# A change to a kernel

A Trainium2 kernel in raw Bass. Each change is traced through the code before it is run; then its result is given, and at the end why.

## The inputs

From the reference program:

~~~python
D_MODEL = 1024
BATCH = 1
SEQ = 1024
DEPTH = 2
DEC_BATCH = 8
DEC_SEQ = 4
PAST_LEN = 2048
PAGE_SIZE = 128
N_A_LAYERS = DEPTH // 2
N_B_LAYERS = DEPTH - N_A_LAYERS
SSM_GROUP = 16
SSM_GROUPS = D_MODEL // SSM_GROUP
SSM_STATE = 64
DT_MIN = 1e-3
DT_MAX = 1e-1
HEAD_DIM = 64
HEADS_PER_BRANCH = D_MODEL // HEAD_DIM
KV_HEADS_PER_BRANCH = 4
Q_PER_KV = HEADS_PER_BRANCH // KV_HEADS_PER_BRANCH
BRANCHES = ((128, 1), (512, 4), (2048, 16))
N_BRANCH = len(BRANCHES)
Q_WIDTH = N_BRANCH * HEADS_PER_BRANCH * HEAD_DIM
KV_WIDTH = N_BRANCH * 2 * KV_HEADS_PER_BRANCH * HEAD_DIM
ATTN_OUT = HEADS_PER_BRANCH * HEAD_DIM
D_FF = 4 * D_MODEL
ROPE_THETA = 10000.0
NORM_EPS = 1e-6
MAX_Q_BLOCK = 128
kernel_name = "yoco_s5_dilated_swa_decode_step"
~~~

The reference program's inputs, by name, type and shape:

~~~text
x_prompt: float32 [1, 1024, 1024]
x_sample: float32 [8, 4, 1024]
cache_kv_w128: float32 [8, 128, 2, 4, 64]
cache_kv_w512: float32 [8, 512, 2, 4, 64]
cache_kv_w2048: float32 [8, 2048, 2, 4, 64]
state_ssm_re: float32 [1, 8, 64, 64]
state_ssm_im: float32 [1, 8, 64, 64]
norm_mix: float32 [2, 1024]
norm_ffn: float32 [2, 1024]
ssm_a_re: float32 [1, 64, 64]
ssm_a_im: float32 [1, 64, 64]
ssm_log_dt: float32 [1, 64]
ssm_b_re: float32 [1, 64, 64, 16]
ssm_b_im: float32 [1, 64, 64, 16]
ssm_c_re: float32 [1, 64, 16, 64]
ssm_c_im: float32 [1, 64, 16, 64]
ssm_d: float32 [1, 1024]
w_glu: float32 [1, 1024, 2048]
kv_norm: float32 [1024]
w_kv: float32 [1024, 1536]
w_q: float32 [1, 1024, 3072]
w_o: float32 [1, 1024, 1024]
w_up: float32 [2, 1024, 4096]
w_down: float32 [2, 4096, 1024]
final_norm: float32 [1024]
~~~

## The kernel

This version passes the check below. Parts that the changes do not touch are left out, as marked.

~~~python
import concourse.bass as bass
from concourse import mybir
from contextlib import ExitStack
F32 = mybir.dt.float32
F32R = mybir.dt.float32r
ACT = mybir.ActivationFunctionType
ALU = mybir.AluOpType
AX = mybir.AxisListType
D = 1024
SEQ = 1024
NS, TS = 8, 4
NSMP = NS * TS
NT = SEQ + NSMP
KT = D // 128
TG, TW = 3, NT // 3
G, PST, GC = 64, 64, 16
NQ = G // 2
L = 8
NCH = SEQ // L
UC = NCH + NS
# ... lines 21 to 28 left out
RS_AT = H_AT + KT * NT * 4
TMP_AT = RS_AT + NT * 4
SMALL_AT = TMP_AT + 2 * NT * 4
XH_AT = SMALL_AT + 4096
XL_AT = XH_AT + KT * NT * 4
HIDH_AT = XL_AT + KT * NT * 4
# ... lines 35 to 44 left out
class Chain:
    def __init__(self, eng, sem, n=0):
        self.eng, self.sem, self.n = eng, sem, n
    def __call__(self, ins):
        self.n += 1
        ins.then_inc(self.sem, 1)
        self.eng.wait_ge(self.sem, self.n)
# ... lines 52 to 56 left out
class Mem:
# ... lines 58 to 61 left out
        self.ps = ctx.enter_context(nc.psum_tensor("PS", [128, 8, 512], F32))
        self.h = self.at("H", [128, KT, NT], F32, H_AT)
        self.rs = self.at("RS", [128, NT], F32, RS_AT)
        self.tmp = self.at("TMP", [128, 2, NT], F32, TMP_AT)
# ... lines 66 to 69 left out
        self.xh = self.at("XH", [128, KT, NT], F32R, XH_AT)
        self.xl = self.at("XL", [128, KT, NT], F32R, XL_AT)
# ... lines 72 to 76 left out
    def at(self, name, shape, dt, offset):
        return self.nc.alloc_sbuf_tensor_at(name, shape, dt, offset=self.base + offset)
    def dram(self, name, shape):
        return self.nc.dram_tensor(name, shape, F32).ap()
class Ahead:
    def __init__(self, nc, m, sig, loads, gain=None):
# ... lines 83 to 86 left out
        for slot, dst, src in self.loads:
            sp.dma_start(dst, src).then_inc(self.w_in[slot], 16)
    def hi(self, act):
        for s in range(2):
            act.wait_ge(self.w_in[s], self.per_slot)
            raw, wh = self.m.raw[:, s, :], self.m.wh[:, s, :]
            if self.gain is None:
                self.nc.scalar.activation(wh, raw, ACT.Copy).then_inc(self.w_hi, 1)
                continue
            for k in range(KT):
                c = slice(256 * k, 256 * k + 256)
                ins = self.nc.scalar.activation(wh[:, c], raw[:, c], ACT.Copy, scale=self.m.gain[:, self.gain, k:k + 1])
            ins.then_inc(self.w_hi, 1)
    def lo(self, dve):
        for s in range(2):
            dve.wait_ge(self.w_hi, s + 1)
            raw, wh, wl = self.m.raw[:, s, :], self.m.wh[:, s, :], self.m.wl[:, s, :]
            if self.gain is None:
                self.nc.vector.tensor_tensor(wl, raw, f32(wh), ALU.subtract).then_inc(self.w_lo, 1)
                continue
            for k in range(KT):
                c = slice(256 * k, 256 * k + 256)
                ins = self.nc.vector.scalar_tensor_tensor(out=wl[:, c], in0=raw[:, c], scalar=self.m.gain[:, self.gain, k:k + 1],
                                                          in1=f32(wh[:, c]), op0=ALU.mult, op1=ALU.subtract)
            ins.then_inc(self.w_lo, 1)
G_MIX0, G_MIX1, G_FFN0, G_FFN1, G_KV, G_FIN, G_SKIP = range(7)
def f32(ap):
    return ap.bitcast(F32)
def load_phase(nc, m, a):
    with ExitStack() as ctx:
        sig = Signals(m, "load")
# ... lines 118 to 121 left out
        block = ctx.enter_context(nc.Block())
# ... lines 123 to 125 left out
        def _(sp):
            xp = a["x_prompt"][0].rearrange("(t p) d -> p t d", p=128)
            sp.dma_start(m.ident[:], a["c_ident"]).then_inc(c_in, 16)
            for i in range(2):
                sp.dma_start(xt[:, 4 * i:4 * i + 4, :], xp[:, 4 * i:4 * i + 4, :]).then_inc(x_in[i], 16)
            sp.dma_start(xt[0:NSMP, 8, :], a["x_sample"].rearrange("n t d -> (n t) d")).then_inc(x_in[2], 16)
        @block.scalar
        def _(act):
            for i, (name, n) in enumerate((("norm_mix", 16), ("norm_ffn", 16))):
                act.dma_start(rows[16 * i:16 * i + 16, :], a[name].rearrange("l (k p) -> (l k) p", p=128)).then_inc(c_in, 16)
            act.dma_start(rows[32:40, :], a["kv_norm"].rearrange("(k p) -> k p", p=128)).then_inc(c_in, 16)
            act.dma_start(rows[40:48, :], a["final_norm"].rearrange("(k p) -> k p", p=128)).then_inc(c_in, 16)
            act.dma_start(rows[48:56, :], a["ssm_d"].rearrange("l (k p) -> (l k) p", p=128)).then_inc(c_in, 16)
            for u in range(1, 18, 2):
                t, half = u // 2, u % 2
                act.wait_ge(turned, u + 1)
                n = nrow(t)
                nc.scalar.activation(m.h[:, 4 * half:4 * half + 4, 128 * t:128 * t + n],
                                     m.ps[:, u % 8, :].rearrange("p (k c) -> p k c", k=4)[:, :, 0:n],
                                     ACT.Copy).then_inc(kept_odd, 1)
# ... lines 146 to 176 left out
def norm_steps(nc, m, ahead=None):
    if m.norm_signals is None:
        sig = Signals(m, "norm")
        m.norm_signals = [sig(n) for n in ("squared", "sq_hi", "sq_lo", "summed", "mean", "root", "rs_step")]
    squared, sq_hi, sq_lo, summed, mean, root, rs_step = m.norm_signals
    now = m.norms
    at = KT * now
# ... lines 184 to 220 left out
        step = Chain(dve, rs_step, 4 * now)
# ... lines 222 to 228 left out
        sig = Signals(m, "split")
        m.split_signals = [sig(n) for n in ("scaled", "x_hi", "x_lo")]
    scaled, x_hi, x_lo = m.split_signals
    at = KT * m.splits
# ... lines 233 to 262 left out
def product(nc, m, bank, wh, wl, xh, xl, kn, sem, ready=None):
# ... lines 264 to 279 left out
def mlp_phase(nc, m, phase, gain, w_up, w_down):
# ... lines 281 to 283 left out
    with ExitStack() as ctx:
        sig = Signals(m, phase)
        ahead = Ahead(nc, m, sig, [(j, m.raw[:, j, :].rearrange("p (k n) -> p k n", k=KT),
# ... lines 287 to 290 left out
        block = ctx.enter_context(nc.Block())
        USED = (2, 4, 8, 12)
        def load(sp, c, j):
            raw = m.raw[:, j % 2, :]
            if j < 2:
                src = up_v[:, :, bass.ds(c * 512 + 256 * j, 256)]
                dst = raw.rearrange("p (k n) -> p k n", k=KT)
            else:
                src = down_v[:, bass.ds(c * 4, 4), 512 * (j - 2):512 * (j - 1)]
# ... lines 300 to 302 left out
        def _(sp):
            ahead.load(sp)
            def body(c):
                for j in range(4):
                    if isinstance(c, int) and c == NC_ - 1 and j >= 2:
                        continue
                    sp.wait_ge(w_lo, 4 * c + j + 1)
                    load(sp, c + (j + 2) // 4, (j + 2) % 4)
            peeled(sp, NC_, body)
# ... lines 312 to 405 left out
def mix_blocks(w, b, gated):
    wv = w.rearrange("(k p) n -> p k n", p=128)
# ... lines 408 to 411 left out
    sig = Signals(m, phase)
# ... lines 413 to 415 left out
def mix_product_phase(nc, m, phase, w, gated, ahead):
    NB = KT if gated else KT // 2
    with ExitStack() as ctx:
        sig = Signals(m, phase)
# ... lines 420 to 424 left out
        block = ctx.enter_context(nc.Block())
# ... lines 426 to 429 left out
        def last(c):
# ... lines 431 to 438 left out
        def _(sp):
            def body(c):
                for s in range(2):
                    if not last(c):
                        sp.wait_ge(w_lo, 2 * c + s + 1)
                        load(sp, 2 * c + s + 2, s)
            loop(sp, body)
        @block.scalar
        def _(act):
            def split_hi(b2, s):
                act.wait_ge(w_in[s], per_load * b2 + per_load)
                nc.scalar.activation(m.wh[:, s, :], m.raw[:, s, :], ACT.Copy).then_inc(w_hi, 1)
            def body(c):
                for s in range(2):
                    if gated:
# ... lines 454 to 456 left out
                        nc.scalar.activation(cols3(m.tmp[:, 0, :]), banks(m, 0), ACT.Sigmoid).then_inc(gate, 1)
# ... lines 458 to 462 left out
        def _(dve):
            def split_lo(n, s):
                dve.wait_ge(w_hi, n + 1)
                nc.vector.tensor_tensor(m.wl[:, s, :], m.raw[:, s, :], f32(m.wh[:, s, :]),
                                        ALU.subtract).then_inc(w_lo, 1)
            def body(c):
                for s in range(2):
                    if gated:
# ... lines 471 to 478 left out
                        nc.vector.tensor_tensor(hv, hv, m.tmp[:, 1, :], ALU.add).then_inc(added, 1)
                    else:
                        for i in range(2):
                            dve.wait_ge(done, 4 * c + 2 * s + i + 1)
                            hv = m.h[:, bass.ds(4 * c + 2 * s + i, 1), :].rearrange("p a (t n) -> p (a t) n", t=TG)
                            nc.vector.tensor_tensor(hv, banks(m, i), hv, ALU.add).then_inc(added, 1)
# ... lines 485 to 488 left out
        def _(pe):
            def body(c):
                first = isinstance(c, int) and c == 0
                for s in range(2):
                    pe.wait_ge(w_lo, 2 * c + s + 1)
                    wh, wl = m.wh[:, s, :], m.wl[:, s, :]
                    for i in range(2):
# ... lines 496 to 501 left out
                                pe.wait_ge(gated_out, 2 * c + s)
                        o = 128 * i
                        product(nc, m, 3 * i, lambda k: wh[:, 256 * k + o:256 * k + o + 128],
                                lambda k: wl[:, 256 * k + o:256 * k + o + 128], m.xh, m.xl, KT, done)
# ... lines 506 to 519 stand in the diff
PI_MAX = 3.1415925
class S5Mem:
# ... lines 522 to 528 stand in the diff
        self.ups = at("UPS", [128, 2, L, UC], F32, STG_AT)
        self.et = at("ET", [128, 4, 2, L, GC], F32, STG_AT)
        self.ksb = at("KSB", [32, 2, 8, 128], F32, STG_AT)
# ... lines 532 to 541 stand in the diff
        self.ldt = at("LDT", [NQ, 2], F32, XS_AT + 13824)
        self.h0r = at("H0R", [128, 2, 2, 128], F32, XS_AT + 13888)
        self.scr = at("SCR", [128, 32, NQ], F32, XS_AT + 15936)
        self.bblk = at("BBLK", [128, NQ, 2, 32], F32, TMP_AT)
        self.ud = m.dram("U_SCRATCH", (D, L, UC))
        self.yd = m.dram("Y_SCRATCH", (D, L, UC))
# ... lines 548 to 550 left out
def by_step(ap):
    return ap.rearrange("p (n t) -> p t n", t=TS)
def s5_norm_phase(nc, m, s, a):
# ... lines 554 to 560 stand in the diff
            pe_part(pe)
        @block.scalar
        def _(act):
            act_part(act)
        @block.vector
        def _(dve):
            nc.vector.memset(s.ups[:, :, 0:TS, NCH:UC], 0.0)
# ... lines 568 to 574 stand in the diff
                nc.vector.scalar_tensor_tensor(out=s.ups[:, k % 2, TS:L, NCH:UC], in0=by_step(m.h[:, k, SEQ:NT]),
                                               scalar=g, in1=by_step(m.rs[:, SEQ:NT]), op0=ALU.mult,
                                               op1=ALU.mult).then_inc(u_made, 1)
        @block.sync
# ... lines 579 to 592 stand in the diff
                pool.dma_start(s.braw[:, i], a["ssm_b_" + n][0].rearrange("(q r) p c -> (r p) q c", r=2)).then_inc(p_in, 16)
                cv = a["ssm_c_" + n][0].rearrange("(b g) c p -> (g c) b p", g=8)
                for r in range(2):
                    pool.dma_start(s.cst[:, i, :, r, :], cv).then_inc(p_in, 16)
                pool.dma_start(s.arow[:, i, :], a["ssm_a_" + n][0].rearrange("(q r) p -> q (r p)", r=2)).then_inc(p_in, 16)
                hv = a["state_ssm_" + n][0].rearrange("n (q r) p -> (n q) (r p)", r=2)
                for j in range(2):
# ... lines 600 to 619 stand in the diff
            shape = list(v.shape)
            shape[axis] = n
            return v.to_broadcast(shape)
        @block.tensor
        def _(pe):
# ... lines 625 to 630 left out
            mm.then_inc(par_t, 1)
            for i in range(2):
                for b in range(8):
# ... lines 634 to 639 stand in the diff
                    pe.wait_ge(e_kept, ch)
                for q in range(4):
                    for i in range(2):
# ... lines 643 to 657 stand in the diff
                    if b >= 2 and half == 0:
                        pe.wait_ge(k_kept, b - 1)
                    for j in range(4):
                        q = 8 * b + 4 * half + j
                        for i in range(2):
                            mm = nc.tensor.matmul(ps[0:32, 4 + 2 * (b % 2) + half, 128 * j:128 * j + 128], s.bblk[:, q, i, :],
# ... lines 664 to 669 stand in the diff
            for q in range(NQ):
                if q >= 4:
                    pe.wait_ge(y_kept0 if q % 2 == 0 else y_kept1, (q - 4) // 2 + 1)
                for r in range(2):
                    bank = 2 * (q % 4) + r
                    half = slice(64 * r, 64 * r + 64)
# ... lines 676 to 685 stand in the diff
            pe.wait_ge(y_kept1, 16)
            for i in range(2):
                nc.tensor.transpose(ps[0:NQ, 0, 128 * i:128 * i + 128], xfin[:, i, :], m.ident[:])
# ... lines 689 to 691 left out
            mm.then_inc(st_t, 1)
        @block.scalar
        def _(act):
            act.wait_ge(step_v, 1)
            nc.scalar.activation(S(3), S(2), ACT.Exp).then_inc(act_v, 1)
            act.wait_ge(step_v, 2)
            nc.scalar.activation(S(5), S(4), ACT.Exp).then_inc(act_v, 1)
# ... lines 699 to 714 stand in the diff
                    act.wait_ge(k_out, 16 * (b - 1))
                nc.scalar.activation(s.ksb[:, b % 2].rearrange("p q n -> p (q n)"),
                                     ps[0:32, 4 + 2 * (b % 2):6 + 2 * (b % 2), :].rearrange("p b n -> p (b n)"),
                                     ACT.Copy).then_inc(k_kept, 1)
            for q in range(1, NQ, 2):
                act.wait_ge(y_done, q + 1)
                nc.scalar.activation(s.u2[:, 2 * q:2 * q + 2, :], ps[:, 2 * (q % 4):2 * (q % 4) + 2, 0:UC],
                                     ACT.Copy).then_inc(y_kept1, 1)
        @block.vector
        def _(dve):
            nc.vector.tensor_copy(s.arow[:, 2, :].rearrange("q (r p) -> q r p", r=2), bc(s.ldt[:], 2, PST)).then_inc(dt_row, 1)
# ... lines 726 to 737 left out
            src = S(6)
            for part in PI_PARTS:
                step(nc.vector.scalar_tensor_tensor(out=S(7), in0=S(10), scalar=-part, in1=src, op0=ALU.mult, op1=ALU.add))
                src = S(7)
# ... lines 742 to 755 left out
            step(nc.vector.tensor_tensor(S(13), S(13), S(14), ALU.add))
            step(nc.vector.tensor_tensor(S(13), S(13), S(12), ALU.mult))
            step(nc.vector.tensor_tensor(S(14), li, ar, ALU.mult))
# ... lines 759 to 766 stand in the diff
            for i, (x, y, op) in enumerate(((0, 1, ALU.subtract), (1, 0, ALU.add))):
                nc.vector.tensor_tensor(qa, s.braw[:, x], zr, ALU.mult)
                step(nc.vector.tensor_tensor(qb, s.braw[:, y], zi, ALU.mult))
                step(nc.vector.tensor_tensor(s.bb[:, i], qa, qb, op))
            for r in range(2):
                half = slice(64 * r, 64 * r + 64)
                last = nc.vector.tensor_copy(s.bblk[half, :, :, 16 * r:16 * r + 16], s.bb[half].rearrange("p i q c -> p q i c"))
# ... lines 774 to 782 left out
            dve.wait_ge(par_t, 2)
            for i in range(2):
                for r in range(2):
# ... lines 786 to 792 stand in the diff
                    dve.wait_ge(et_turned, ch)
                pwr = [bc(s.pw[:, i, 7::-1, qs].rearrange("p t q -> p q t"), 3, GC) for i in range(2)]
                bv = [bc(s.bb[:, i, qs, :], 2, L) for i in range(2)]
                for i, (x, y, op) in enumerate(((0, 1, ALU.subtract), (1, 0, ALU.add))):
                    nc.vector.tensor_tensor(v3(pa, 4, L, GC), pwr[0], bv[x], ALU.mult)
                    step(nc.vector.tensor_tensor(v3(pb, 4, L, GC), pwr[1], bv[y], ALU.mult))
                    ins = nc.vector.tensor_tensor(s.et[:, :, i], v3(pa, 4, L, GC), v3(pb, 4, L, GC), op)
                    if i == 0:
# ... lines 801 to 836 stand in the diff
                last = nc.vector.tensor_tensor(sv[j], s.h0[:, x], lam4[y], ALU.mult)
            step(last)
            step(nc.vector.tensor_tensor(sv[0], sv[0], sv[1], ALU.subtract))
            step(nc.vector.tensor_tensor(sv[2], sv[2], sv[3], ALU.add))
            nc.vector.tensor_tensor(s.sx[:, 0], s.sx[:, 0], sv[0], ALU.add)
            nc.vector.tensor_tensor(s.sx[:, 1], s.sx[:, 1], sv[2], ALU.add).then_inc(scanned, 1)
            for q in range(0, NQ, 2):
                dve.wait_ge(y_done, q + 1)
                nc.vector.tensor_copy(s.u2[:, 2 * q:2 * q + 2, :], ps[:, 2 * (q % 4):2 * (q % 4) + 2, 0:UC]).then_inc(y_kept0, 1)
# ... lines 846 to 898 stand in the diff
                                               in1=s.yp[:, k].rearrange("p t j -> p j t"),
                                               op0=ALU.mult, op1=ALU.add)
                nc.vector.scalar_tensor_tensor(out=t[:, SEQ:NT].rearrange("p (n t) -> p n t", t=TS),
                                               in0=t[:, SEQ:NT].rearrange("p (n t) -> p n t", t=TS), scalar=d,
# ... lines 903 to 927 stand in the diff
        at = m.at
        self.ssb = at("SSB", [128, 3, 4, 256], F32, H_AT)
        self.raw2 = at("RAW2", [128, 2048], F32, H_AT)
# ... lines 931 to 943 left out
        self.qs = at("QS", [128, 3, 8, NSMP], F32, TOP_AT + 3840)
# ... lines 945 to 976 left out
    act_part, pe_part, dve_part, _ = norm_split(nc, m, None, ahead)
    with ExitStack() as ctx:
        spilled = Signals(m, "at")("spilled")
        block = ctx.enter_context(nc.Block())
        @block.sync
        def _(sp):
            ahead.load(sp)
            sp.dma_start(s.hd, m.h[:]).then_inc(spilled, 16)
            sp.wait_ge(spilled, 16)
        @block.tensor
        def _(pe):
            pe_part(pe)
        @block.scalar
        def _(act):
            act_part(act)
        @block.vector
        def _(dve):
            dve_part(dve)
def attention_phase(nc, m, s, a, outs, ahead):
    ps = m.ps
# ... lines 997 to 1008 left out
    with ExitStack() as ctx:
        sig = Signals(m, "at")
# ... lines 1011 to 1013 left out
        scores, maxed, ttr, expd, p_turned, p_kept0, p_kept1, pv, o_kept = (sig(n) for n in (
            "scores", "maxed", "ttr", "expd", "p_turned", "p_kept0", "p_kept1", "pv", "o_kept"))
        k_st, o_st, v_st, vs_st = [sig("k_st0"), sig("k_st1")], [sig(f"o_st{i}") for i in range(RO)], sig("v_st"), sig("vs_st")
        block = ctx.enter_context(nc.Block())
# ... lines 1018 to 1023 left out
        def _(pool):
            pool.dma_start(s.mask[:], a["c_mask"]).then_inc(mask_in, 16)
            for w in range(18):
# ... lines 1027 to 1038 left out
                src = wkv[:, :, 512 * b + 256 * h:512 * b + 256 * h + 256] if st == 0 else \
# ... lines 1040 to 1074 left out
        def _(act):
            def split_hi(w):
# ... lines 1077 to 1081 left out
                for k in range(KT):
                    ins = nc.scalar.activation(wh[:, k, :], raw_view(w)[:, k, :], ACT.Copy, scale=m.gain[:, g, k:k + 1])
                ins.then_inc(w_hi, 1)
            def keep_turned(b, st, t):
                p = PJ * b + 9 * st + t
                act.wait_ge(turn, p + 1)
                src = ps[:, 4 + p % 2, :]
# ... lines 1089 to 1097 left out
            def exps(u, b, t, gl):
# ... lines 1099 to 1102 left out
                for r in range(4):
                    c = 4 * gl + r
                    ins = nc.scalar.activation(s.p[:, u % 2, r, 0:w], s.ssb[:, u % 3, r, 0:w], ACT.Exp, scale=0.125,
# ... lines 1106 to 1139 left out
        def _(dve):
            count = [0]
            def split_lo(w):
# ... lines 1143 to 1145 left out
                for k in range(KT):
                    ins = nc.vector.scalar_tensor_tensor(out=wl[:, k, :], in0=raw_view(w)[:, k, :], scalar=m.gain[:, g, k:k + 1],
# ... lines 1148 to 1307 left out
def sample_phase(nc, m, s, a):
    ps = m.ps
    with ExitStack() as ctx:
        sig = Signals(m, "sm")
# ... lines 1312 to 1314 left out
        p_turned, kept_p, pv, out_kept = (sig(n) for n in ("p_turned", "kept_p", "pv", "out_kept"))
# ... lines 1316 to 1323 left out
        block = ctx.enter_context(nc.Block())
# ... lines 1325 to 1371 left out
        def _(dve):
            nc.vector.memset(qb[:], 0.0).then_inc(qb_zero, 1)
            dve.wait_ge(qb_zero, 1)
            for pair in range(2):
                for kl in range(2):
                    for r in range(2):
                        h0 = 8 * pair + 4 * kl + r
                        q0 = 4 * pair + 2 * kl
                        for b in range(3):
                            ins = nc.vector.tensor_copy(qb[64 * kl:64 * kl + 64, b, pair, :, h0:h0 + 3:2],
# ... lines 1382 to 1398 left out
            for pair in range(2):
                for kl in range(2):
                    for r in range(2):
                        h0 = 4 * pair + 2 * kl
                        src = pv_v[64 * kl:64 * kl + 64, pair, :, 4 * kl + r:4 * kl + r + 3:2]
# ... lines 1404 to 1467 left out
def combine_phase(nc, m, s, ahead):
    ps = m.ps
    with ExitStack() as ctx:
        sig = Signals(m, "co")
        o_in, h_in, step_s, ex, exd, summed, turned, x_hi, x_lo = (sig(n) for n in (
# ... lines 1473 to 1477 left out
        block = ctx.enter_context(nc.Block())
# ... lines 1479 to 1493 left out
        def _(act):
            for t in range(NTT):
                act.wait_ge(ex, t + 1)
                nc.scalar.activation(cc[:, t % 2, 5:8, :], cc[:, t % 2, 2:5, :], ACT.Exp).then_inc(exd, 1)
                act.wait_ge(turned, t + 1)
                b = 2 * (t % 2)
                nc.scalar.activation(m.xh[:, :, 128 * t:128 * t + 128], ps[:, b:b + 2, :].rearrange("p b (k n) -> p (b k) n", k=4),
                                     ACT.Copy).then_inc(x_hi, 1)
                if t == NTT - 2:
                    ahead.hi(act)
            nc.scalar.activation(m.xh[:, :, SEQ:NT], s.at_s[:], ACT.Copy).then_inc(x_hi, 1)
# ... lines 1505 to 1536 left out
        def _(pe):
            for t in range(NTT):
                pe.wait_ge(summed, t + 1)
                if t >= 2:
                    pe.wait_ge(x_lo, t - 1)
                for k in range(KT):
                    mm = nc.tensor.transpose(ps[:, 2 * (t % 2) + k // 4, 128 * (k % 4):128 * (k % 4) + 128],
                                             o3[:, t % 2, 0, 128 * k:128 * k + 128], m.ident[:])
                mm.then_inc(turned, 1)
def final_phase(nc, m, outs):
    ps = m.ps
    with ExitStack() as ctx:
        sig = Signals(m, "fin")
        act_part, pe_part, dve_part, _ = norm_steps(nc, m)
        scaled, turned, kept0, kept1 = (sig(n) for n in ("scaled", "turned", "kept0", "kept1"))
        y_out = [sig("y_out0"), sig("y_out1")]
        yf = m.at("YF", [128, KT, NT], F32, XH_AT)
        yr = m.at("YR", [128, 2, D], F32, XL_AT)
        block = ctx.enter_context(nc.Block())
# ... lines 1556 to 1558 left out
        def _(pe):
            pe_part(pe)
            pe.wait_ge(scaled, KT)
            for t in range(9):
                n = rows(t)
                if t >= 2:
                    pe.wait_ge(kept0, t - 1)
                    pe.wait_ge(kept1, t - 1)
                for k in range(KT):
                    mm = nc.tensor.transpose(ps[0:n, 4 + 2 * (t % 2) + k // 4, 128 * (k % 4):128 * (k % 4) + 128],
                                             yf[:, k, 128 * t:128 * t + n], m.ident[:])
                mm.then_inc(turned, 1)
        @block.scalar
        def _(act):
            act_part(act)
            for t in range(9):
                n = rows(t)
                act.wait_ge(turned, t + 1)
                if t >= 2:
                    act.wait_ge(y_out[t % 2], 16 * (t // 2))
                nc.scalar.activation(yr[0:n, t % 2, 0:512], ps[0:n, 4 + 2 * (t % 2), :], ACT.Copy).then_inc(kept0, 1)
        @block.vector
        def _(dve):
            dve_part(dve)
            for k in range(KT):
                nc.vector.scalar_tensor_tensor(out=yf[:, k, :], in0=m.h[:, k, :], scalar=m.gain[:, G_FIN, k:k + 1],
                                               in1=m.rs[:], op0=ALU.mult, op1=ALU.mult).then_inc(scaled, 1)
            for t in range(9):
                n = rows(t)
                dve.wait_ge(turned, t + 1)
                if t >= 2:
                    dve.wait_ge(y_out[t % 2], 16 * (t // 2))
                nc.vector.tensor_copy(yr[0:n, t % 2, 512:1024], ps[0:n, 5 + 2 * (t % 2), :]).then_inc(kept1, 1)
        @block.sync
        def _(sp):
            for t in range(9):
                n = rows(t)
                sp.wait_ge(kept0, t + 1)
                sp.wait_ge(kept1, t + 1)
                dst = outs[0][0, 128 * t:128 * t + 128, :] if t < NTT else outs[1].rearrange("n t d -> (n t) d")
                sp.dma_start(dst, yr[0:n, t % 2, :]).then_inc(y_out[t % 2], 16)
            sp.wait_ge(y_out[0], 16 * 5)
            sp.wait_ge(y_out[1], 16 * 4)
def program(nc, a, outs):
    with ExitStack() as ctx:
# ... lines 1604 to 1611 stand in the diff
        mlp_phase(nc, m, "mlp0", G_FFN0, a["w_up"][0], a["w_down"][0])
        kv = attention_ahead(nc, m, a)
        attention_norm_phase(nc, m, at, kv)
# ... lines 1615 to 1621 left out
_SHAPES = [(1, SEQ, D), (NS, TS, D)] + [(1, min(w, SEQ), 2, NKV, HD) for w, _ in BR] + [(NS, TS, 2, NKV, HD)] * 3 \
    + [(1, 1, G, PST)] * 2 + [(1, NS, G, PST)] * 2
def _constants(np):
# ... lines 1625 to 1628 left out
    for b, (_, dil) in enumerate(BR):
# ... lines 1630 to 1647 left out
    nn, tt = np.arange(32) // TS, np.arange(32) % TS
# ... lines 1649 to 1657 left out
def kernel(**inputs):
# ... lines 1659 to 1665 left out
    outs = [nc.dram_tensor(f"out_{i}", s, F32, kind="ExternalOutput").ap() for i, s in enumerate(_SHAPES)]
# ... lines 1667 to 1669 left out
~~~

## The check

Each version is built for the chip and then run in the instruction-level simulator with its race detector on. The run must end, and the outputs must be finite and agree with the reference within bounds. A version can fail by a data race, a semaphore race, a deadlock, NaN or inf, wrong values, a read of memory that it has not written, or a refusal by the build. The simulator fills memory that was never written with NaN and refuses most reads of bytes that still belong to an earlier tile.

## Change 1, to the kernel above

~~~diff
--- before.py
+++ after.py
@@ -506,14 +506,15 @@
             loop(pe, body)
 U2_AT = XH_AT
 XS_AT = U2_AT + G * UC * 4
-T_AT = XS_AT + (NCH + 1) * 2 * NQ * 4
+T_AT = XS_AT + UC * 2 * NQ * 4
 W_AT = T_AT + G * 128 * 4
 STG_AT = W_AT + NQ * 2 * 144 * 4
 PW_AT = STG_AT + 2 * L * UC * 4
 CRI_AT = PW_AT + 2 * 9 * NQ * 4
 BB_AT = CRI_AT + 2 * NQ * GC * 4
-H0_AT = BB_AT + 2 * NQ * GC * 4
-SX_AT = H0_AT + 2 * NS * NQ * 4
+LAM_AT = BB_AT + 2 * NQ * GC * 4
+SX_AT = LAM_AT + 4 * NQ * 4
+YPS_AT = SX_AT + 2 * NS * NQ * 4
 TWO_PI_INV = 0.15915494309189535
 MAGIC = 12582912.0
 PI_PARTS = (6.28125, 0.0019340515136718750, 1.2556659146e-06)
@@ -522,7 +523,7 @@
     def __init__(self, m):
         at = m.at
         self.u2 = at("U2", [128, G, UC], F32, U2_AT)
-        self.xs = at("XS", [128, NCH + 1, 2, NQ], F32, XS_AT)
+        self.xs = at("XS", [128, UC, 2, NQ], F32, XS_AT)
         self.e = at("E", [128, NQ, 2, 128], F32, T_AT)
         self.t = at("T", [128, G, 128], F32, T_AT)
         self.w = at("W", [128, NQ, 2, 9, GC], F32, W_AT)
@@ -532,10 +533,13 @@
         self.pw = at("PW", [128, 2, 9, NQ], F32, PW_AT)
         self.cri = at("CRI", [128, 2, NQ, GC], F32, CRI_AT)
         self.bb = at("BB", [128, 2, NQ, GC], F32, BB_AT)
-        self.h0 = at("H0", [128, 2, NS, NQ], F32, H0_AT)
+        self.h0 = at("H0", [128, 2, NS, NQ], F32, SMALL_AT + 1824)
+        self.lam = at("LAM", [128, 2, 2, NQ], F32, LAM_AT)
+        self.wt = at("WT", [128, 4, 9, GC], F32, STG_AT + 4096)
+        self.ncr = at("NCR", [128, NQ, GC], F32, STG_AT + 4096 + 2304)
         self.sx = at("SX", [128, 2, NS, NQ], F32, SX_AT)
-        self.yp = at("YP", [128, KT, L, NCH], F32, HIDH_AT)
-        self.yps = at("YPS", [128, KT, TS, NS], F32, HIDH_AT + KT * SEQ * 4)
+        self.yp = at("YP", [128, KT, L, NCH], F32, T_AT)
+        self.yps = at("YPS", [128, KT, TS, NS], F32, YPS_AT)
         self.braw = at("BRAW", [128, 2, NQ, GC], F32, XS_AT)
         self.cst = at("CST", [128, 2, 8, 2, PST], F32, XS_AT + 4096)
         self.arow = at("AROW", [NQ, 3, 128], F32, XS_AT + 12288)
@@ -554,7 +558,8 @@
     with ExitStack() as ctx:
         sig = Signals(m, "u")
         act_part, pe_part, dve_part, _ = norm_steps(nc, m)
-        zeroed, u_made, u_out, u_in, p_in = sig("zeroed"), sig("u_made"), sig("u_out"), sig("u_in"), sig("p_in")
+        u_made, p_in = sig("u_made"), sig("p_in")
+        u_out = [sig("u_out0"), sig("u_out1")]
         block = ctx.enter_context(nc.Block())
         @block.tensor
         def _(pe):
@@ -568,7 +573,7 @@
             dve_part(dve)
             for k in range(KT):
                 if k >= 2:
-                    dve.wait_ge(u_out, 16 * (k - 1))
+                    dve.wait_ge(u_out[k % 2], 16 * (k // 2))
                 g = m.gain[:, G_MIX0, k:k + 1]
                 nc.vector.scalar_tensor_tensor(out=s.ups[:, k % 2, :, 0:NCH], in0=by_chunk(m.h[:, k, 0:SEQ]), scalar=g,
                                                in1=by_chunk(m.rs[:, 0:SEQ]), op0=ALU.mult, op1=ALU.mult).then_inc(u_made, 1)
@@ -579,14 +584,9 @@
         def _(sp):
             for k in range(KT):
                 sp.wait_ge(u_made, 2 * k + 2)
-                if k:
-                    sp.wait_ge(u_out, 16 * k)
-                sp.dma_start(s.ud[128 * k:128 * k + 128], s.ups[:, k % 2]).then_inc(u_out, 16)
-            sp.wait_ge(u_out, 16 * KT)
-            src = s.ud.rearrange("(g c) t n -> c t g n", c=GC)
-            for t in range(L):
-                sp.dma_start(s.u2[GC * t:GC * t + GC, :, :], src[:, t]).then_inc(u_in, 16)
-            sp.wait_ge(u_in, 16 * L)
+                if k >= 2:
+                    sp.wait_ge(u_out[k % 2], 16 * (k // 2))
+                sp.dma_start(s.ud[128 * k:128 * k + 128], s.ups[:, k % 2]).then_inc(u_out[k % 2], 16)
         @block.gpsimd
         def _(pool):
             for i, n in enumerate(("re", "im")):
@@ -600,20 +600,23 @@
                     pool.dma_start(s.h0r[:, i, j, :], hv[128 * j:128 * j + 128, :]).then_inc(p_in, 16)
             pool.dma_start(s.ldt[:], a["ssm_log_dt"][0].rearrange("(q r) -> q r", r=2)).then_inc(p_in, 16)
             pool.wait_ge(p_in, 16 * 13)
-def s5_phase(nc, m, s, outs):
+    return u_out
+def s5_phase(nc, m, s, outs, u_out):
     ps = m.ps
     with ExitStack() as ctx:
         sig = Signals(m, "s5")
         dt_row, par_t, par_v, act_v, step_v = sig("dt_row"), sig("par_t"), sig("par_v"), sig("act_v"), sig("step_v")
-        bb_ready, w_ready, et_ready, et_turned, e_kept = (sig(n) for n in ("bb_ready", "w_ready", "et_ready", "et_turned", "e_kept"))
-        inc_done, inc_kept, k_done, k_kept, k_out, t_zero, t_in = (sig(n) for n in ("inc_done", "inc_kept", "k_done", "k_kept", "k_out", "t_zero", "t_in"))
-        scanned, y_done, y_kept0, y_kept1, y_out, y_in, st_t, st_kept, st_out = (sig(n) for n in (
-            "scanned", "y_done", "y_kept0", "y_kept1", "y_out", "y_in", "st_t", "st_kept", "st_out"))
+        w_ready, et_ready, et_turned, e_kept = (sig(n) for n in ("w_ready", "et_ready", "et_turned", "e_kept"))
+        inc_done, inc_kept, k_done, k_kept, k_out, t_in = (sig(n) for n in ("inc_done", "inc_kept", "k_done", "k_kept", "k_out", "t_in"))
+        u_in, c_ready, w_step = sig("u_in"), sig("c_ready"), sig("w_step")
+        scanned, y_done, y_kept0, y_kept1, y_out0, y_out1, y_in, st_t, st_kept, st_out = (sig(n) for n in (
+            "scanned", "y_done", "y_kept0", "y_kept1", "y_out0", "y_out1", "y_in", "st_t", "st_kept", "st_out"))
         block = ctx.enter_context(nc.Block())
+        y_out = [y_out0, y_out1]
         S = lambda i: s.scr[:, i, :]
         strow = m.at("STROW", [128, 6, 128], F32, BB_AT)
-        xfin = m.at("XFIN", [128, 2, NQ], F32, SMALL_AT + 1856)
-        xtmp = m.at("XTMP", [128, 2, 2, NQ], F32, SMALL_AT + 1344)
+        xfin = m.at("XFIN", [128, 2, NQ], F32, TMP_AT + 8192)
+        xtmp = m.at("XTMP", [128, 2, 2, NQ], F32, SMALL_AT + 1312)
         stmp = m.at("STMP", [128, 4, NS, NQ], F32, CRI_AT)
         def bc(ap, axis, n):
             v = ap.unsqueeze(axis)
@@ -634,6 +637,18 @@
                     mm = nc.tensor.transpose(ps[:, 2 + 2 * i + b // 4, 128 * (b % 4):128 * (b % 4) + 128],
                                              s.cst[:, i, b].rearrange("p r c -> p (r c)"), m.ident[:])
             mm.then_inc(par_t, 1)
+            def increments(ch):
+                pe.wait_ge(e_kept, ch + 1)
+                if ch == 0:
+                    pe.wait_ge(u_in, 16 * L)
+                for q in range(4 * ch, 4 * ch + 4):
+                    if q >= 4:
+                        pe.wait_ge(inc_kept, q - 3)
+                    for i in range(2):
+                        for r in range(2):
+                            mm = nc.tensor.matmul(ps[64 * r:64 * r + 64, q % 4, UC * i:UC * i + UC],
+                                                  s.e[:, q, i, 64 * r:64 * r + 64], s.u2[:, 2 * q + r, :], start=True, stop=True)
+                    mm.then_inc(inc_done, 1)
             for ch in range(8):
                 pe.wait_ge(et_ready, ch + 1)
                 if ch:
@@ -643,15 +658,9 @@
                         mm = nc.tensor.transpose(ps[:, 6 + q // 2, 256 * (q % 2) + 128 * i:256 * (q % 2) + 128 * i + 128],
                                                  s.et[:, q, i].rearrange("p t c -> p (t c)"), m.ident[:])
                 mm.then_inc(et_turned, 1)
-            for q in range(NQ):
-                pe.wait_ge(e_kept, q // 4 + 1)
-                if q >= 4:
-                    pe.wait_ge(inc_kept, q - 3)
-                for i in range(2):
-                    for r in range(2):
-                        mm = nc.tensor.matmul(ps[64 * r:64 * r + 64, q % 4, UC * i:UC * i + UC],
-                                              s.e[:, q, i, 64 * r:64 * r + 64], s.u2[:, 2 * q + r, :], start=True, stop=True)
-                mm.then_inc(inc_done, 1)
+                if ch:
+                    increments(ch - 1)
+            increments(7)
             for b in range(4):
                 pe.wait_ge(w_ready, 1)
                 for half in range(2):
@@ -664,6 +673,7 @@
                                                   s.w[:, q, i, 0:L, :].rearrange("p t c -> p (t c)"), start=(i == 0), stop=(i == 1))
                 mm.then_inc(k_done, 1)
             pe.wait_ge(t_in, 16 * 16)
+            pe.wait_ge(u_in, 16 * (L + TS))
             pe.wait_ge(scanned, 1)
             pe.wait_ge(inc_kept, NQ)
             pe.wait_ge(k_kept, 4)
@@ -676,10 +686,8 @@
                     nc.tensor.matmul(ps[:, bank, 0:UC], s.t[:, 2 * q + r, :], s.u2[:, 2 * q + r, :], start=True, stop=True)
                     for i in range(2):
                         wv = s.w[half, q, i, 1:9, :].rearrange("p t c -> p (t c)")
-                        nc.tensor.matmul(ps[:, bank, 0:NCH], wv, s.xs[half, 0:NCH, i, q], start=False, stop=False,
-                                         skip_group_check=True)
-                        mm = nc.tensor.matmul(ps[64:128, bank, NCH:UC], wv[:, 0:64], s.h0[half, i, :, q],
-                                              start=False, stop=False, skip_group_check=True)
+                        mm = nc.tensor.matmul(ps[:, bank, 0:UC], wv, s.xs[half, 0:UC, i, q], start=False, stop=False,
+                                              skip_group_check=True)
                 mm.then_inc(y_done, 1)
             pe.wait_ge(scanned, 2)
             pe.wait_ge(y_kept0, 16)
@@ -699,16 +707,20 @@
             act.wait_ge(step_v, 9)
             nc.scalar.activation(S(8), S(7), ACT.Sin).then_inc(act_v, 1)
             nc.scalar.activation(S(9), S(7), ACT.Sin, scale=0.5).then_inc(act_v, 1)
+            def keep_increments(ch):
+                for q in range(4 * ch, 4 * ch + 4):
+                    act.wait_ge(inc_done, q + 1)
+                    v = ps[:, q % 4, 0:2 * UC].rearrange("p (i n) -> p n i", i=2)
+                    nc.scalar.activation(s.xs[:, 1:NCH + 1, :, q], v[:, 0:NCH, :], ACT.Copy)
+                    nc.scalar.activation(s.sx[:, :, :, q], ps[:, q % 4, 0:2 * UC].rearrange("p (i n) -> p i n", i=2)[:, :, NCH:UC],
+                                         ACT.Copy).then_inc(inc_kept, 1)
             for ch in range(8):
                 act.wait_ge(et_turned, ch + 1)
                 nc.scalar.activation(s.e[:, 4 * ch:4 * ch + 4].rearrange("p q i s -> p (q i s)"),
                                      ps[:, 6:8, :].rearrange("p b n -> p (b n)"), ACT.Copy).then_inc(e_kept, 1)
-            for q in range(NQ):
-                act.wait_ge(inc_done, q + 1)
-                v = ps[:, q % 4, 0:2 * UC].rearrange("p (i n) -> p n i", i=2)
-                nc.scalar.activation(s.xs[:, 1:NCH + 1, :, q], v[:, 0:NCH, :], ACT.Copy)
-                nc.scalar.activation(s.sx[:, :, :, q], ps[:, q % 4, 0:2 * UC].rearrange("p (i n) -> p i n", i=2)[:, :, NCH:UC],
-                                     ACT.Copy).then_inc(inc_kept, 1)
+                if ch:
+                    keep_increments(ch - 1)
+            keep_increments(7)
             for b in range(4):
                 act.wait_ge(k_done, b + 1)
                 if b >= 2:
@@ -759,8 +771,8 @@
             step(nc.vector.tensor_tensor(S(15), S(11), ai, ALU.mult))
             step(nc.vector.tensor_tensor(S(14), S(14), S(15), ALU.subtract))
             step(nc.vector.tensor_tensor(S(14), S(14), S(12), ALU.mult))
-            pa = s.w[:, 0:8].rearrange("p q i t c -> p (q i t c)")
-            pb = s.w[:, 8:16].rearrange("p q i t c -> p (q i t c)")
+            pa = s.w[:, 28:30].rearrange("p q i t c -> p (q i t c)")
+            pb = s.w[:, 30:32].rearrange("p q i t c -> p (q i t c)")
             v3 = lambda ap, n, x, y: ap[:, 0:n * x * y].rearrange("p (n x y) -> p n x y", n=n, x=x)
             zr, zi = bc(S(13), 2, GC), bc(S(14), 2, GC)
             qa, qb = pa[:, 0:NQ * GC].rearrange("p (q c) -> p q c", c=GC), pb[:, 0:NQ * GC].rearrange("p (q c) -> p q c", c=GC)
@@ -786,7 +798,13 @@
                     half = slice(64 * r, 64 * r + 64)
                     src = ps[half, 2 + 2 * i:4 + 2 * i, :].rearrange("p b (q r c) -> p (b q) r c", r=2, c=GC)[:, :, r, :]
                     last = nc.vector.tensor_copy(s.cri[half, i], src)
-            step(last)
+            last.then_inc(c_ready, 1)
+            for i in range(2):
+                nc.vector.tensor_copy(s.lam[:, 0, i], s.pw[:, 0, 8, :])
+            nc.vector.tensor_copy(s.lam[:, 1, 0], s.pw[:, 1, 8, :])
+            nc.vector.tensor_scalar(s.lam[:, 1, 1], s.pw[:, 1, 8, :], -1.0, None, ALU.mult)
+            for i in range(2):
+                dve.wait_ge(u_out[i], 16 * (KT // 2))
             for ch in range(8):
                 qs = slice(4 * ch, 4 * ch + 4)
                 if ch:
@@ -801,36 +819,15 @@
                         step(ins)
                 ins.then_inc(et_ready, 1)
                 dve.wait_ge(et_ready, ch + 1)
-            dve.wait_ge(inc_done, NQ)
-            wa, wb = [s.t[:, 18 * j:18 * j + 18, :].rearrange("p g n -> p (g n)")[:, 0:2304].rearrange(
-                "p (q t c) -> p q t c", t=9, c=GC) for j in range(2)]
-            for h in range(2):
-                qs = slice(16 * h, 16 * h + 16)
-                pv = [bc(s.pw[:, i, :, qs].rearrange("p t q -> p q t"), 3, GC) for i in range(2)]
-                cv = [bc(s.cri[:, i, qs, :], 2, 9) for i in range(2)]
-                nc.vector.tensor_tensor(wa, pv[0], cv[0], ALU.mult)
-                step(nc.vector.tensor_tensor(wb, pv[1], cv[1], ALU.mult))
-                step(nc.vector.tensor_tensor(s.w[:, qs, 0], wa, wb, ALU.subtract))
-                step(nc.vector.tensor_tensor(wa, pv[1], cv[0], ALU.mult))
-                nc.vector.tensor_tensor(wb, pv[0], cv[1], ALU.mult)
-                step(nc.vector.tensor_scalar(wa, wa, -1.0, None, ALU.mult))
-                ins = nc.vector.tensor_tensor(s.w[:, qs, 1], wa, wb, ALU.subtract)
-                if h == 0:
-                    step(ins)
-                else:
-                    ins.then_inc(w_ready, 1)
-            dve.wait_ge(w_ready, 1)
-            nc.vector.memset(s.t[:], 0.0).then_inc(t_zero, 1)
             dve.wait_ge(inc_kept, NQ)
             step(nc.vector.memset(s.xs[:, 0], 0.0))
             tt = xtmp[:]
-            lam8 = bc(s.pw[:, :, 8, :], 2, 2)
             for j in range(NCH):
-                step(nc.vector.tensor_tensor(tt, lam8, bc(s.xs[:, j], 1, 2), ALU.mult))
+                step(nc.vector.tensor_tensor(tt, s.lam[:], bc(s.xs[:, j], 1, 2), ALU.mult))
                 step(nc.vector.tensor_tensor(s.xs[:, j + 1], s.xs[:, j + 1], tt[:, 0], ALU.add))
-                nc.vector.tensor_tensor(s.xs[:, j + 1, 0], s.xs[:, j + 1, 0], tt[:, 1, 1], ALU.subtract)
-                step(nc.vector.tensor_tensor(s.xs[:, j + 1, 1], s.xs[:, j + 1, 1], tt[:, 1, 0], ALU.add))
-            nc.vector.tensor_copy(xfin[:], s.xs[:, NCH]).then_inc(scanned, 1)
+                step(nc.vector.tensor_tensor(s.xs[:, j + 1], s.xs[:, j + 1], tt[:, 1, ::-1], ALU.add))
+            step(nc.vector.tensor_copy(xfin[:], s.xs[:, NCH]))
+            nc.vector.tensor_copy(s.xs[:, NCH:UC].rearrange("p n i q -> p i n q"), s.h0[:]).then_inc(scanned, 1)
             lam4 = [bc(s.pw[:, i, 4, :], 1, NS) for i in range(2)]
             sv = [stmp[:, i] for i in range(4)]
             for j, (x, y) in enumerate(((0, 0), (1, 1), (0, 1), (1, 0))):
@@ -846,53 +843,91 @@
             dve.wait_ge(st_t, 1)
             nc.vector.tensor_copy(strow[0:NQ, 0:2, :].rearrange("p i n -> p (i n)"), ps[0:NQ, 0, 0:256])
             nc.vector.tensor_copy(strow[:, 2:6, :].rearrange("p i n -> p (i n)"), ps[:, 1, :]).then_inc(st_kept, 1)
+        @block.gpsimd
+        def _(pool):
+            pool.wait_ge(c_ready, 1)
+            for i in range(2):
+                pool.wait_ge(u_out[i], 16 * (KT // 2))
+            wstep = Chain(pool, w_step)
+            wstep(nc.gpsimd.tensor_scalar(s.ncr[:], s.cri[:, 0], -1.0, None, ALU.mult))
+            for ch in range(8):
+                qs = slice(4 * ch, 4 * ch + 4)
+                if ch == 7:
+                    pool.wait_ge(et_ready, 8)
+                pv = [bc(s.pw[:, i, :, qs].rearrange("p t q -> p q t"), 3, GC) for i in range(2)]
+                cr, ci, ncr = (bc(x, 2, 9) for x in (s.cri[:, 0, qs, :], s.cri[:, 1, qs, :], s.ncr[:, qs, :]))
+                for i, (x, y) in enumerate(((cr, 0), (ncr, 1))):
+                    nc.gpsimd.tensor_tensor(s.w[:, qs, i], pv[y], x, ALU.mult)
+                    wstep(nc.gpsimd.tensor_tensor(s.wt[:], pv[1 - y], ci, ALU.mult))
+                    ins = nc.gpsimd.tensor_tensor(s.w[:, qs, i], s.w[:, qs, i], s.wt[:], ALU.subtract)
+                    if (ch, i) == (7, 1):
+                        ins.then_inc(w_ready, 1)
+                    else:
+                        wstep(ins)
+            pool.wait_ge(inc_done, NQ)
+            nc.gpsimd.memset(s.t[:], 0.0).then_inc(w_ready, 1)
+            yk = s.yd.rearrange("(k p) t n -> k p t n", p=128)
+            for rg in range(4):
+                pool.wait_ge(y_out[rg % 2], 16 * L * (rg // 2 + 1))
+                for k in (2 * rg, 2 * rg + 1):
+                    pool.dma_start(s.yp[:, k], yk[k, :, :, 0:NCH]).then_inc(y_in, 16)
+                    pool.dma_start(s.yps[:, k], yk[k, :, 0:TS, NCH:UC]).then_inc(y_in, 16)
+            pool.wait_ge(y_in, 32 * KT)
         @block.sync
         def _(sp):
+            src = s.ud.rearrange("(g c) t n -> c t g n", c=GC)
+            for i in range(2):
+                sp.wait_ge(u_out[i], 16 * (KT // 2))
+            for t in range(L):
+                sp.dma_start(s.u2[GC * t:GC * t + GC, :, :], src[:, t]).then_inc(u_in, 16)
+            sp.wait_ge(inc_done, NQ)
+            for t in range(TS):
+                sp.dma_start(s.u2[GC * t:GC * t + GC, :, NCH:UC], src[:, TS + t, :, NCH:UC]).then_inc(u_in, 16)
             for b in range(4):
                 sp.wait_ge(k_kept, b + 1)
                 if b:
                     sp.wait_ge(k_out, 16 * b)
                 sp.dma_start(s.kd[:, 8 * b:8 * b + 8, :], s.ksb[:, b % 2]).then_inc(k_out, 16)
             sp.wait_ge(k_out, 64)
-            sp.wait_ge(t_zero, 1)
+            sp.wait_ge(w_ready, 2)
             tv = s.t[:].rearrange("p (q r) n -> p q r n", r=2)
             for t in range(L):
                 for r in range(2):
                     sp.dma_start(tv[GC * t:GC * t + GC, :, r, GC * t:128],
                                  s.kd[16 * r:16 * r + 16, :, 0:128 - GC * t]).then_inc(t_in, 16)
             yv = s.yd.rearrange("(g c) t n -> c t g n", c=GC)
-            sp.wait_ge(y_kept0, 16)
-            sp.wait_ge(y_kept1, 16)
-            for t in range(L):
-                sp.dma_start(yv[:, t], s.u2[GC * t:GC * t + GC, :, :]).then_inc(y_out, 16)
+            for rg in range(4):
+                sp.wait_ge(y_kept0, 4 * rg + 4)
+                sp.wait_ge(y_kept1, 4 * rg + 4)
+                if rg >= 2:
+                    sp.wait_ge(y_out[rg % 2], 16 * L * (rg // 2))
+                gs = slice(16 * rg, 16 * rg + 16)
+                for t in range(L):
+                    sp.dma_start(yv[:, t, gs], s.u2[GC * t:GC * t + GC, gs, :]).then_inc(y_out[rg % 2], 16)
             sp.wait_ge(st_kept, 1)
             for i in range(2):
                 sp.dma_start(outs[8 + i].rearrange("a b (q r) p -> (a b q) (r p)", r=2), strow[0:NQ, i, :]).then_inc(st_out, 16)
                 ov = outs[10 + i].rearrange("a n (q r) p -> (a n q) (r p)", r=2)
                 for j in range(2):
                     sp.dma_start(ov[128 * j:128 * j + 128, :], strow[:, 2 + 2 * i + j, :]).then_inc(st_out, 16)
-            sp.wait_ge(y_out, 16 * L)
-            yk = s.yd.rearrange("(k p) t n -> k p t n", p=128)
-            for k in range(KT):
-                sp.dma_start(s.yp[:, k], yk[k, :, :, 0:NCH]).then_inc(y_in, 16)
-                sp.dma_start(s.yps[:, k], yk[k, :, TS:L, NCH:UC]).then_inc(y_in, 16)
-            sp.wait_ge(y_in, 32 * KT)
             sp.wait_ge(st_out, 96)
 def s5_gelu_phase(nc, m, s, ahead):
     with ExitStack() as ctx:
         sig = Signals(m, "gelu")
         u_made, summed, gelu, x_hi, x_lo = sig("u_made"), sig("summed"), sig("gelu"), sig("x_hi"), sig("x_lo")
         ge = m.at("GELU", [128, 2, NT], F32, TOP_AT)
+        order = [KT - 1] + list(range(KT - 1))
         block = ctx.enter_context(nc.Block())
         @block.vector
         def _(dve):
-            def add(k):
-                t = m.tmp[:, k % 2, :]
-                if k >= 2:
-                    dve.wait_ge(gelu, k - 1)
+            def add(i):
+                k = order[i]
+                t = m.tmp[:, i % 2, :]
+                if i >= 2:
+                    dve.wait_ge(gelu, i - 1)
                 nc.vector.scalar_tensor_tensor(out=t, in0=m.h[:, k, :], scalar=m.gain[:, G_MIX0, k:k + 1], in1=m.rs[:],
                                                op0=ALU.mult, op1=ALU.mult).then_inc(u_made, 1)
-                dve.wait_ge(u_made, k + 1)
+                dve.wait_ge(u_made, i + 1)
                 d = m.gain[:, G_SKIP, k:k + 1]
                 nc.vector.scalar_tensor_tensor(out=t[:, 0:SEQ].rearrange("p (j t) -> p j t", t=L),
                                                in0=t[:, 0:SEQ].rearrange("p (j t) -> p j t", t=L), scalar=d,
@@ -903,25 +938,28 @@
                                                in1=s.yps[:, k].rearrange("p t n -> p n t"),
                                                op0=ALU.mult, op1=ALU.add).then_inc(summed, 1)
             add(0)
-            ahead.lo(dve)
-            for k in range(KT):
-                if k + 1 < KT:
-                    add(k + 1)
-                dve.wait_ge(x_hi, k + 1)
-                nc.vector.tensor_tensor(m.xl[:, k, :], ge[:, k % 2, :], f32(m.xh[:, k, :]), ALU.subtract).then_inc(x_lo, 1)
+            for i, k in enumerate(order):
+                if i + 1 < KT:
+                    add(i + 1)
+                if i == 4:
+                    ahead.lo(dve)
+                dve.wait_ge(x_hi, i + 1)
+                nc.vector.tensor_tensor(m.xl[:, k, :], ge[:, i % 2, :], f32(m.xh[:, k, :]), ALU.subtract).then_inc(x_lo, 1)
         @block.sync
         def _(sp):
+            sp.wait_ge(summed, 1)
             ahead.load(sp)
         @block.scalar
         def _(act):
-            ahead.hi(act)
-            for k in range(KT):
-                act.wait_ge(summed, k + 1)
-                if k >= 2:
-                    act.wait_ge(x_lo, k - 1)
-                nc.scalar.activation(ge[:, k % 2, :], m.tmp[:, k % 2, :], ACT.Gelu_apprx_tanh).then_inc(gelu, 1)
-                act.wait_ge(gelu, k + 1)
-                nc.scalar.activation(m.xh[:, k, :], ge[:, k % 2, :], ACT.Copy).then_inc(x_hi, 1)
+            for i, k in enumerate(order):
+                act.wait_ge(summed, i + 1)
+                if i >= 2:
+                    act.wait_ge(x_lo, i - 1)
+                nc.scalar.activation(ge[:, i % 2, :], m.tmp[:, i % 2, :], ACT.Gelu_apprx_tanh).then_inc(gelu, 1)
+                act.wait_ge(gelu, i + 1)
+                nc.scalar.activation(m.xh[:, k, :], ge[:, i % 2, :], ACT.Copy).then_inc(x_hi, 1)
+                if i == 3:
+                    ahead.hi(act)
 RO = 4
 class AttnMem:
     def __init__(self, m):
@@ -1604,8 +1642,8 @@
         m = Mem(nc, ctx)
         s5, at = S5Mem(m), AttnMem(m)
         load_phase(nc, m, a)
-        s5_norm_phase(nc, m, s5, a)
-        s5_phase(nc, m, s5, outs)
+        u_out = s5_norm_phase(nc, m, s5, a)
+        s5_phase(nc, m, s5, outs, u_out)
         glu = mix_ahead(nc, m, "glu", a["w_glu"][0], True)
         s5_gelu_phase(nc, m, s5, glu)
         mix_product_phase(nc, m, "glu", a["w_glu"][0], True, glu)
~~~

### Trace

1. The hunks in diff order.
- Offsets: XS grows to UC entries, H0 leaves its slot, and LAM and YPS are added.
- S5Mem: `h0` goes to SMALL+1824, `wt`/`ncr` to STG+4096 and +6400, and `yp` to T_AT. `lam` and `yps` get their own slots.
- Norm phase: `u_out` becomes two semaphores. The `u2` load moves to the next phase.
- s5 signals: `bb_ready` and `t_zero` go. `u_in`, `c_ready`, `w_step` and `y_out0/1` come. `xfin` and `xtmp` move.
- PE: increments (banks 0..3) interleave with the E transposes (banks 6,7). The sample state rides in `xs[0:UC]`.
- ACT: `keep_increments` interleaves too.
- DVE: `pa`/`pb` move to w rows 28..31, the W build leaves, and the scan uses `lam`.
- Pool: builds W, clears `t`, and loads `yp`/`yps`.
- SP: loads `u2`, reloads the sample columns, and stores y in four groups.
- Gelu phase: k order 7,0..6, with `ahead` later.

2. Sizes. From XH_AT: U2 34816, XS 136·64·4 = 34816, T 32768, W 36864, STG 8704, PW 2304, CRI 4096, BB 4096, LAM 512, SX 2048, YPS 1024. The sum is 162048. Before XH lie H 33792, RS 4224, TMP 8448 and SMALL 4096, which sum to 50560. Together they make 212608 past H_AT. The Trainium skill's SBUF page gives about 208 KiB, 212992 bytes. H_AT and `base` are in left-out lines. With both zero, a few hundred bytes remain.

3. Small overlays. `h0` spans 1824..3872 of 4096. `xtmp` spans 1312..1824. `xfin` spans TMP 8192..8448, behind `bblk` (8192 bytes) and ending at TMP's end. `et` takes STG 0..4096, `wt` 4096..6400, `ncr` 6400..8448 of 8704. What occupies SMALL below 1312 is left out.

4. Do `u_out` counts fit? Four stores go to each semaphore. k=2 waits for 16 on `u_out[0]`, and k=7 waits for 48 on `u_out[1]`. The end needs 64 = `16 * (KT // 2)`. SP waits too before k≥2, so no two DMAs share one in flight. STG is reused by `et` (DVE) and by `wt`/`ncr` (Pool), and both engines wait for 64 on both first. SP also waits before it reads `ud`. Closed.

5. Do the interleaved increments deadlock or collide? PE ch=0 turns E. At ch=1 it turns, then q=0..3 wait only `e_kept` 1 and `u_in` 128. At ch=2, q=4 waits `inc_kept` 1, which ACT gives in its ch=1 round. In the last call q=31 waits `inc_kept` 28, given by ACT as it drains q=27. Banks 2,3 also held the C transposes read into `cri`, but `et_ready` 1 follows those DVE copies. `xs` writes over `braw`/`cst`/`scr` follow `e_kept` 1, hence the DVE work before `et_ready` 1. The `bb` the loop reads lies elsewhere. No cycle.

6. Is W equal? i=0: re·cr − im·ci. i=1: im·(−cr) − re·ci, the old expression. Pool chains `ncr`, `wt` and each subtract. Its chunk 7 writes w rows 28..31, where `pa`/`pb` live, after `et_ready` 8. PE waits `w_ready` 1 before K. `ksb` over `wt`/`ncr` is written only after `k_done`, so after W.

7. Is the scan right? `lam[1]` = (im, −im). tt[1] = (im·xr, −im·xi), and reversed it adds −im·xi to re and im·xr to im. `xfin` is copied under `step` before `xs[:, NCH:UC]` takes `h0`. Chunk j reads xs[j]. Values agree.

8. Are the samples right? `ups` holds zeros at t 0..3 and values at 4..7, so the increments match the old ones. After `inc_done` 32, SP puts steps 4..7 in rows 0..3 of the sample columns. PE waits `u_in` 192. T is filled only at columns from 16t on, so outputs at t 0..3 use rows 0..3, and W powers 1..4 act on `h0`. `yps` reads steps 0:TS. Consistent.

9. Does `yp` in T_AT race with PE? rg=0: SP waits `y_kept0` 4 and `y_kept1` 4, meaning q≤7 or groups 0..15. Pool waits `y_out[0]` 128, then writes yp[0], yp[1], bytes 0..8191 = T groups 0..15. rg=3 waits `y_out[1]` 256 and covers groups 48..63. SP waits 128 before rg=2 adds to the same semaphore. Ordered.

10. Who still reads CRI when it is reused? `stmp = m.at("STMP", [128, 4, NS, NQ], F32, CRI_AT)` is 4·8·32·4 = 4096 bytes, exactly `cri`'s 4096. The old DVE built W itself, so its stream order and `dve.wait_ge(w_ready, 1)` stood before the scratch writes. Both are removed. Now Pool reads `s.cri[:, 0, qs, :]` and `s.cri[:, 1, qs, :]` for chunks 0..7.

11. Does anything order those reads before DVE's `tensor_tensor(sv[j], s.h0[:, x], lam4[y], ALU.mult)`? After the ET loop DVE waits `inc_kept` 32. That comes from ACT behind `inc_done`, which PE gives behind `e_kept` and `u_in`. PE meets `w_ready` only after `increments(7)`, and `inc_done` 32 has already been given. The scan then waits only on DVE's own `step_v`. `scanned` is an increment, not a wait. The waits on `y_done`, which would carry `w_ready`, stand after the `sv` writes. Pool's `et_ready` 8 and `inc_done` waits order Pool behind others, never DVE behind Pool. So sv[0] writes cri bytes 0..1023 while Pool's chunk reads are unordered with it. The overview page of the Trainium skill says engines run independently and order only through semaphores.

12. How likely is an actual overlap? Pool has 48 operations of 576 elements. DVE has 128 trips of three chained operations first. Pool probably ends earlier in time, so values would stay right. The missing edge remains on every schedule.

13. Gelu: order i=0 is k=7, and loads start after `summed` 1. ACT's `hi` after i=3 and DVE's `lo` at i=4 wait on `w_in` and `w_hi` only, with no cycle. Where `raw`, `wh`, `wl` and `ge` lie against `yp`/`yps` is left out.

14. The forecast rests on step 11: Pool's reads of `cri` against DVE's writes of `stmp` on the same 4096 bytes, with no semaphore path. Space is tight but fits if the base is zero. The arithmetic and the other handshakes hold. A race report is expected first, with doubt only because the two accesses lie far apart in time.

Verdict before the run: it fails with a data race (chance of passing: 27 in 100).

### Result

The version failed with a data race.

~~~text
RaceCondition: Single-core race (core 0)
WRITE(STMP_485) without proper synchronization with prior op READ(CRI_72) which is Pool instruction #19, but this WRITE is only synchronized with Pool instructions through #17.
Prior Instruction I-2277 :  PL TensorScalarPtr wait:S[u_u_out1]>=64 out=[dt.float32@NCR_77_set:[[512, 128], [1, 512]]] in=[dt.float32@CRI_72_set:[[1024, 128], [1, 512]], -1] op0=AluOpType.mult reverse0=False op1=AluOpType.bypass reverse1=False apply_transpose=False is_tensor_scalar_addr=False is_scalar_tensor_tensor=False is_tensor_tensor_scan=False negate_second_output=False  update:S[s5_w_step]++1
Current Instruction I-2226 : DVE TensorTensor out=[dt.float32@STMP_485_set:[[1024, 128], [1, 256]]] in=[dt.float32@H0_74_set:[[512, 128], [1, 256]], dt.float32@PW_71_set+128:[[576, 128], [0, 8], [1, 32]]] op=AluOpType.mult 
~~~

## Trying a fix

Step 11 found it. `STMP_485` and `CRI_72` share `CRI_AT`. Pool instruction #19, the `NCR_77` operation, reads `cri`, while DVE's write is ordered only through Pool #17. The repair must supply DVE with a wait covering Pool's whole W build, not `ncr` alone.

~~~diff
--- before.py
+++ after.py
@@ -829,4 +829,5 @@
             step(nc.vector.tensor_copy(xfin[:], s.xs[:, NCH]))
             nc.vector.tensor_copy(s.xs[:, NCH:UC].rearrange("p n i q -> p i n q"), s.h0[:]).then_inc(scanned, 1)
+            dve.wait_ge(w_ready, 1)
             lam4 = [bc(s.pw[:, i, 4, :], 1, NS) for i in range(2)]
             sv = [stmp[:, i] for i in range(4)]
~~~

The first `w_ready` increment ends Pool's last W operation, so every `cri` read precedes all four `stmp` writes. The second comes from Pool's later `memset`, after the counted one. Pool needs `et_ready` 8, given by DVE before its scan, so no cycle arises. `scanned` 1 is already given. No space is added. Remaining doubt lies in hidden overlays of SMALL and of `raw` and `wh` in the gelu phase. Chance of passing: 80 in 100.

The patched version passed the check.

The run confirms that waiting for the first `w_ready` closes the race and that the hidden overlays trip no check; the patched version was not run on a chip. The patch cures the fault. Given up is only the overlap of DVE's state products with an unfinished W build. The forecast's "all four `stmp` writes" is miscounted: after the four products, `sv[0]` and `sv[2]` are written again, making six, all behind the wait.

## Why change 1 failed

The deciding rule, from the overview page of the Trainium skill, is that engines run independently and synchronize only through semaphores, and unsynchronized access is a real hazard.

Before the change DVE built W itself, so its own queue and `dve.wait_ge(w_ready, 1)` protected these bytes. A chip has the same missing edge. Should Pool be late, `W` would be built from overwritten `cri`. No run shows whether a chip's timing would ever expose that.

The trace in hindsight. The forecast before change 1 was right. Step 11 decided it, after step 10 had found the shared bytes. The message reports the earlier `ncr` read instead of a chunk read; the same edge is missing for both, and the same wait covers both.

Step 6 is false in "Pool chains `ncr`, `wt` and each subtract": 15 of the 16 subtracts go through `wstep`, and the one at `(7, 1)` goes to `w_ready` alone. Its conclusion stands.

Steps 2, 3 and 13 left placements to unprinted lines. Step 12's relative timing is a guess and no run shows it. The report settles step 14's doubt: the checker asks for an ordering, however far apart the accesses lie. The patched version's pass also shows that the space fits.

To carry over. When work moves to another engine, list every buffer it reads or writes, including scratch placed at the same address under another name. Check that each later write of those bytes, and each later read of what it wrote, is still ordered after the new engine's accesses, by a direct wait or through a chain of semaphores.
